# A change to a kernel

A Trainium2 kernel in raw Bass. Each change is traced through the code before it is run; then its result is given, and at the end why.

## The inputs

From the reference program:

~~~python
D_MODEL = 1024
BATCH = 1
SEQ = 1024
DEPTH = 1
DEC_BATCH = 8
DEC_SEQ = 1
PAST_LEN = 1024
PAGE_SIZE = 128
MIX_W = D_MODEL
LRU_W = MIX_W // 2
LRU_BLOCKS = 8
LRU_BW = LRU_W // LRU_BLOCKS
CONV_W = 4
LRU_C = 8.0
N_HEADS = 8
HEAD_DIM = (MIX_W - LRU_W) // N_HEADS
ATT_W = N_HEADS * HEAD_DIM
N_KV_HEADS = 2
KV_GROUP = N_HEADS // N_KV_HEADS
ROT_DIM = HEAD_DIM // 4
ROPE_THETA = 500000.0
IDX_HEADS = 4
IDX_DIM = 64
TOPK_MAX = 256
Q_BLOCK = 128
D_FF = -(-8 * D_MODEL // (3 * 256)) * 256
EPS = 1e-6
IN_SIZES = (LRU_W, LRU_W, ATT_W, N_KV_HEADS * HEAD_DIM, N_KV_HEADS * HEAD_DIM,
            IDX_HEADS * IDX_DIM, IDX_DIM, IDX_HEADS)
IN_W = sum(IN_SIZES)
kernel_name = 'hymba_rglru_dsa_decode_step'
~~~

The reference program's inputs, by name, type and shape:

~~~text
x_prompt: float32 [1, 1024, 1024]
x_sample: float32 [8, 1, 1024]
cache_k: float32 [1, 80, 128, 2, 64]
cache_v: float32 [1, 80, 128, 2, 64]
cache_ik: float32 [1, 80, 128, 64]
state_h: float32 [1, 8, 512]
state_conv: float32 [1, 8, 3, 512]
page_table: int32 [8, 8]
c_prompt: float32 [1, 1024]
c_sample: float32 [8, 1024]
ada_w: float32 [1, 1024, 6144]
ada_b: float32 [1, 6144]
ln1_g: float32 [1, 1024]
w_in: float32 [1, 1024, 2116]
conv_w: float32 [1, 4, 512]
conv_b: float32 [1, 512]
lru_wa: float32 [1, 8, 64, 64]
lru_ba: float32 [1, 512]
lru_wx: float32 [1, 8, 64, 64]
lru_bx: float32 [1, 512]
lru_lambda: float32 [1, 512]
q_norm_g: float32 [1, 64]
k_norm_g: float32 [1, 64]
gn_lru_g: float32 [1, 512]
gn_att_g: float32 [1, 512]
w_out: float32 [1, 1024, 1024]
ln2_g: float32 [1, 1024]
w_gate: float32 [1, 1024, 2816]
w_up: float32 [1, 1024, 2816]
w_down: float32 [1, 2816, 1024]
~~~

## The kernel

This version passes the check below. Parts that the changes do not touch are left out, as marked.

~~~python
from contextlib import ExitStack
import numpy as np
import concourse.bass as bass
from concourse import mybir
P = 128
ALU = mybir.AluOpType
ACT = mybir.ActivationFunctionType
AX = mybir.AxisListType
F32 = mybir.dt.float32
F32R = mybir.dt.float32r
BF16 = mybir.dt.bfloat16
I32 = mybir.dt.int32
D = 1024
KD = D // P
T = 1024
NB = 8
NTOK = T + NB
NCH = 3
CW = NTOK // NCH
TAIL = CW - NB
# ... lines 21 to 23 left out
LT = LRU // P
# ... lines 25 to 31 left out
PG = 8
NPOOL = 80
NKEY = PG * P + 1
# ... lines 35 to 51 left out
NPAIR = NB // 2
# ... lines 53 to 61 left out
SLOTS = 3
U_ALL = U_FFN + FB * UPB
S_OFF = {}
_o = 0
for _i in range(FIRST_SEL, NTT):
    S_OFF[_i] = _o
    _o += P * (_i + 1)
S_DEC = _o
S_ALL = _o + NKEY
SEL = [(i, P, P * (i + 1), S_OFF[i]) for i in range(FIRST_SEL, NTT)] + [(NTT, NB, NKEY, S_DEC)]
NSEL = len(SEL)
SEL_ACT = 4
KEY_BITS = 32
def score_banks(i, g):
# ... lines 76 to 84 stand in the diff
ADA = 12
ADA_1 = 4
ADA_ORDER = (2, 3, 0, 1) + tuple(range(4, ADA))
HT = T // 2
ACT_NORM = (1, 4, 6)
NG = NTT * NKV
AHEAD = 2
NLG = (AHEAD + 1) * GRP
def tile_of(n):
    return n // NKV
def first_item(n):
    return 2 + key_count(n) + min(n + 1, NG - 2)
def q_item(n):
    return n if n < 2 else 2 + key_count(n - 2) + (n - 2)
# ... lines 99 to 106 left out
def unit_bit(u):
    return UNIT_BIT[u]
# ... lines 109 to 112 left out
def build(nc, a, o):
    ctx = ExitStack()
    with ctx:
        def sb(name, shape, dt=F32):
            return ctx.enter_context(nc.sbuf_tensor(name, shape, dt))
        def sem(name):
            return ctx.enter_context(nc.semaphore(name))
# ... lines 120 to 130 left out
        nsp = sb("nsp", [P, 4, LT])
# ... lines 132 to 134 left out
        keyK = sb("keyK", [P, NSEL], I32)
        keyC = sb("keyC", [P, NSEL], I32)
        keyXs = [sb(f"keyX{i}", [P, NSEL], I32) for i in range(2)]
        keyX = keyXs[0]
        keyM = sb("keyM", [P, NSEL], I32)
        keep = sb("keep", [P, NSEL], I32)
        keyN = sb("keyN", [P, NSEL], I32)
        keyL = sb("keyL", [P, 2, NSEL], I32)
        negb = sb("negb", [P, 1])
        cnt = sb("cnt", [P, NSEL])
# ... lines 145 to 156 left out
        RH, RP = base, base + 2 * KD * NTOK * 4
        size = 2 * KD * NTOK * 4 + 146688 + 1024
        ctx.enter_context(nc.sbuf_tensor("arena", [P, size // 4], F32))
        def at(name, shape, off, dt=F32):
            return nc.alloc_sbuf_tensor_at(name, shape, dt, offset=off)
        A_X = RP + 27328
        hH = at("hH", [P, KD, NTOK], RH, F32R)
        hL = at("hL", [P, KD, NTOK], RH + KD * NTOK * 4, F32R)
        xin = at("xin", [P, NTT, D], RH)
# ... lines 166 to 169 left out
        xhat = at("xhat", [P, KD, NTOK], RH)
        adaS = [at("ada_scale", [P, KD, 1024], RP), at("ada_shift", [P, KD, 1024], RH + KD * NTOK * 4)]
# ... lines 172 to 204 left out
        IPG = RP + 130304
        ipg = [at(f"ipg{i}", [P, PG, P], IPG + 4096 * i) for i in range(NPAIR)]
        ikb = [at(f"ikb{i}", [P, PG * P], RP + 8192 if i == 0 else IPG + 4096 * (i - 1)) for i in range(NPAIR)]
        reld = at("reld", [32, PG * P], IPG)
        sqh = [at(f"squares{j}", [P, ALLT, (h1 - h0) * HD], off) for j, ((h0, h1), off) in
               enumerate(zip(PHASE_HEADS, (IPG, IPG + 4608, Q5 + 16576)))]
        rth = [at(f"rotary{j}", [P, 4, ALLT * (h1 - h0) * HALF], off) for j, ((h0, h1), off) in
               enumerate(zip(PHASE_HEADS, (IPG + 13824, IPG, Q5 + 25792)))]
        bits = at("bits", [P, 62], RP + 15872, I32)
        bounds = at("bounds", [P, NSEL], RP + 16128)
        junk = at("junk", [P, S_ALL], RP + 27648, BF16)
        eqb = at("eqb", [P, NKEY], RP + 29760)
        preb = at("preb", [P, NKEY], RP + 33920)
        xr = at("xr", [P, LT, NTOK + 3], Q5)
        gel = at("gel", [P, LT, NTOK], Q5 + 16576)
        adb = at("adb", [P, KD, 512], IPG)
        mrowb = [at(f"mrowb{i}", [P, 256], off) for i, off in enumerate((RP + 38304, RP + 146688))]
        kT = at("kT", [P, NKV, 2, T], RH, F32R)
        stk = at("stk", [P, NH, 2, HD], RH + 16384)
        qT = at("qT", [P, NLG, P], RH + 20480, F32R)
        lg = [at(f"lg{i}", [P, T], off) for i, off in
              enumerate([RH + 26624 + 4096 * i for i in range(9)] + [RP + 27648, RP + 31744, RING + 32768])]
        pT = [at(f"pT{i}", [P, GRP * P], Q5 + 2048 * i) for i in range(4)]
# ... lines 228 to 234 stand in the diff
        vpg = [at(f"vpg{i}", [P, PG, P], off) for i, off in
               enumerate([Q5 + 8192, Q5 + 12288, Q5, Q5 + 4096] + [IPG + 4096 * i for i in range(4)])]
        kbT = [at(f"kbT{i}", [P, NKEY], RP + 39744 + 4160 * i) for i in range(2)]
        dlg = at("dlg", [64, NKEY], RP + 48064)
        dpT = at("dpT", [P, PG * 64 + 32], RP + 52192)
        qb = at("qb", [P, NB, 72], RP + 54368)
        knew = at("knew", [P, NB], RP + 56672)
        ptl = at("ptl", [NB, 96], RP + 56704)
        ddg = at("ddg", [64, 64], RP + 57088)
        pvS = at("pvS", [P, 2 * P], RP + 57344)
        gsq = at("gsq", [P, KD, NTOK], RH)
        nr = [at("nr0", [P, NTOK], RP + 22976), at("nr1", [P, NTOK], RP + 18432)]
        gss = at("gss", [P, LT, NB], Q5 + 14880)
        sqs = at("sqs", [P, KD, NB], Q5 + 15008)
        dgg = [at(f"dgg{g}", [P, ALLT, P], RH + 33024 + 16512 * g) for g in range(2)]
        mixH = at("mixH", [P, KD, NTOK], RH, F32R)
        mixL = at("mixL", [P, KD, NTOK], RH + KD * NTOK * 4, F32R)
        h2H = at("h2H", [P, KD, NTOK], RH, F32R)
        h2L = at("h2L", [P, KD, NTOK], RH + KD * NTOK * 4, F32R)
# ... lines 254 to 261 left out
        yo = [at(f"yo{i}", [P, D], RH + 4096 * i) for i in range(ALLT)]
        ps = ctx.enter_context(nc.psum_tensor("ps", [P, 8, 512], F32))
        spill = nc.dram_tensor("x_feature_major", (P, KD, NTOK), F32).ap()
        def wide(b):
            return ps[:, b:b + 3, 0:CW]
        def cols(ap):
            return ap.rearrange("p (c n) -> p c n", c=NCH)
# ... lines 269 to 273 left out
        s_ada = [sem(f"ada_loaded{i}") for i in range(ADA_1)]
# ... lines 275 to 277 left out
        s_nsp = sem("softplus_ready")
        s_adp = sem("ada_product")
        s_row = sem("ada_row_evacuated")
        s_modk = sem("ada_columns")
# ... lines 282 to 320 left out
        s_ivp = [sem(f"index_then_v_pages_loaded{i}") for i in range(NPAIR)]
# ... lines 322 to 326 left out
        s_diq = sem("decode_index_query")
        s_diw = sem("decode_index_query_laid_out")
        s_dnk = sem("decode_new_key_product")
        s_dnr = sem("decode_new_key_relu")
        s_dsc = sem("decode_scores")
        s_thr = sem("threshold_ready")
        s_sgn = sem("signs_summed")
        s_kept = sem("kept_keys_marked")
        s_sel = sem("selection_done")
        s_wr = [sem(f"unit_loaded{i}") for i in range(SLOTS)]
        s_wH = sem("unit_high")
        s_wL = sem("unit_low")
        s_un = sem("unit_used")
        s_lev = sem("lru_evacuated")
# ... lines 341 to 347 stand in the diff
        s_lt = sem("lasts_transposed")
        s_lte = sem("lasts_evacuated")
        s_kl = sem("k_low")
        s_kt = sem("k_transposed")
# ... lines 352 to 358 stand in the diff
        s_pn = sem("probs_scaled")
        s_bt = sem("bank_transposed")
        s_bte = sem("bank_evacuated")
        s_pv = sem("key_block_mixed")
        s_hd = sem("heads_placed")
        s_dqt = sem("decode_q_transposed")
        s_dqe = sem("decode_q_evacuated")
        s_dkt = sem("decode_keys_transposed")
        s_dke = sem("decode_keys_evacuated")
        s_dlg = sem("decode_logits")
        s_dmx = sem("decode_max")
        s_dex = sem("decode_exp")
        s_dpn = sem("decode_probs")
        s_dpt = sem("decode_probs_transposed")
# ... lines 373 to 415 left out
        def _(sp):
# ... lines 417 to 443 left out
            def index_pages(b):
                for g in range(PG):
                    page = sp.value_load(pt_sb[0:1, b * PG + g:b * PG + g + 1], min_val=0, max_val=NPOOL - 1)
                    sp.dma_start(ipg[b // 2][:, g, (b % 2) * HD:(b % 2 + 1) * HD],
                                 a["cache_ik"][0][bass.ds(page, 1), :, :].rearrange("a s d -> (a s) d")
                                 ).then_inc(s_ivp[b // 2], 16)
# ... lines 450 to 481 left out
            def load_ada(j):
                if j > ADA_1:
# ... lines 484 to 495 left out
            load_ada(ADA_1)
            for u in range(SLOTS, 6):
                load_lru(u)
            load_ada(ADA_1 + 1)
            load_lru(6)
            load_ada(ADA_1 + 2)
            load_lru(7)
            for j in range(ADA_1 + 3, ADA):
                load_ada(j)
            def pages(dst, name, ready, b):
                for g in range(PG):
                    page = sp.value_load(pt_sb[0:1, b * PG + g:b * PG + g + 1], min_val=0, max_val=NPOOL - 1)
                    sp.dma_start(dst[b][:, g, :],
                                 a[name][0][bass.ds(page, 1)].rearrange("a s k d -> (a s) (k d)")
                                 ).then_inc(ready, 16)
            sp.wait_ge(s_qkr, 1)
            sp.dma_start(o["k_prompt"][0, 0].rearrange("(t p) k d -> p t (k d)", p=P),
                         qk[:, 0:NTT, NH * HD:QK]).then_inc(s_kvst, 16)
# ... lines 514 to 520 stand in the diff
                pages(kpg, "cache_k", s_pg, b)
            for b in (4, 5):
                pages(vpg, "cache_v", s_ivp[b // 2], b)
            def load_out(g):
                n = g % KD
                load_unit(U_OUT + g, out_src[:, :, n * P:(n + 1) * P])
            for g in range(SLOTS):
                sp.wait_ge(s_dkt, g + 1)
                load_out(g)
            sp.wait_ge(s_hd, NG)
            sp.dma_start(xT[:, 0:3, :], spill[:, 0:3, :]).then_inc(s_spill, 16)
            for b in range(2, 4):
                pages(vpg, "cache_v", s_ivp[b // 2], b)
            for g in range(SLOTS, 6):
# ... lines 535 to 577 left out
        def _(pool):
# ... lines 579 to 584 left out
            z_, acc_, z2 = sp2[:, 1, :], sp2[:, 2, :], nsp[:, 2, :]
# ... lines 586 to 597 left out
            pool.tensor_tensor(acc_, acc_, nsp[:, 3, :], ALU.add)
            pool.drain()
            pool.tensor_scalar(nsp[:, 0, :], acc_, -C_LRU, None, ALU.mult)
            pool.tensor_scalar(nsp[:, 1, :], acc_, C_LRU, None, ALU.mult)
            pool.drain().then_inc(s_nsp, 1)
# ... lines 603 to 659 left out
            def conv(c):
                acc, tmp, new = gel[:, 2, :], gel[:, 3, :], xr[:, c, 3:3 + NTOK]
# ... lines 662 to 664 left out
                pool.tensor_copy(lasts[:, 36 + c:48:4], xr[:, c, T:T + 3])
                pool.tensor_copy(lasts[:, 48 + c:80:4], xr[:, c, 3 + T:3 + NTOK])
                pool.tensor_scalar(acc[:, 0:T], xr[:, c, 0:T], cw[0], vec[:, V_CB + c:V_CB + c + 1], ALU.mult, ALU.add)
                pool.tensor_scalar(acc[:, T:NTOK], cst[:, :, 0, c], cw[0], vec[:, V_CB + c:V_CB + c + 1],
                                   ALU.mult, ALU.add)
                for i in range(1, 3):
                    pool.tensor_scalar(tmp[:, 0:T], xr[:, c, i:i + T], cw[i], None, ALU.mult)
# ... lines 672 to 691 left out
            pool.memset(xr[:, :, 0:3], 0.0)
# ... lines 693 to 716 left out
        def _(act):
            A = nc.scalar.activation
            act.wait_ge(s_c, 16 * 3)
            A(c_si[:], c_in[:], ACT.Silu).then_inc(s_csi, 1)
            act.wait_ge(s_clr, 1)
            A(sqj[0:NB, :], xs_in[:], ACT.Square, accum_out=ssq[0:NB, NTT:ALLT])
            act.drain()
            for i in range(NTT):
                act.wait_ge(s_x[i], 16)
                A(sqj[:], xin[:, i, :], ACT.Square, accum_out=ssq[:, i:i + 1])
# ... lines 727 to 729 left out
            A(ssq[:], ssq[:], ACT.Sqrt).then_inc(s_rt, 1)
            act.wait_ge(s_mte, 3)
            A(sp2[:, 0, :], sp2[:, 0, :], ACT.Exp, scale=-1.0).then_inc(s_exl, 1)
            def ada_row(j, rows):
                act.wait_ge(s_adp, j + 1)
                if j >= 2:
                    act.wait_ge(s_modk, j - 1)
# ... lines 737 to 748 left out
            def normed_high(m):
                hf, k = m // KD, m % KD
                tok = slice(hf * HT, (hf + 1) * HT)
                if k in ACT_NORM:
                    if m >= 4:
                        act.wait_ge(s_l, m - 2)
                    A(tt[m % 4][:], xhat[:, k, tok], ACT.Identity, bias=mod[:, k, 0:1], scale=g1p[:, k, 0:1])
# ... lines 756 to 775 left out
            def scores_relu(i, h0=0, h1=IH):
                w = P * (i + 1)
                for h in range(h0, h1):
# ... lines 779 to 783 left out
                    A(relu[g % 2][:, 0:w], ps[:, b0:b1, :].rearrange("p b n -> p (b n)")[:, 0:w],
# ... lines 785 to 808 left out
            A(nkey[:], ps[0:32, 6, 0:1], ACT.Relu).then_inc(s_dnr, 1)
# ... lines 810 to 823 left out
            A(reld[:], ps[0:32, 6:8, :].rearrange("p b n -> p (b n)"), ACT.Relu).then_inc(s_dir, 1)
# ... lines 825 to 841 left out
            def signs(r):
                act.wait_ge(s_thr, r + 1)
                for n in range(SEL_ACT, NSEL):
                    i, m, w, off = SEL[n]
                    ins = A(junk[0:m, off:off + w], score[0:m, off:off + w], ACT.Sign, scale=-1.0,
                            bias=keyXs[r % 2][0:m, n:n + 1].bitcast(F32), accum_out=cnt[0:m, n:n + 1])
                act.drain().then_inc(s_sgn, 1)
            def unit_evac(u):
                act.wait_ge(s_un, u + 1)
                if u >= 1:
                    act.wait_ge(s_modk, ADA_1 + u)
                bank = 3 * ((u + 1) % 2)
                if u < LT:
                    nc.scalar.copy(cols(xr[:, u, 3:3 + NTOK]), wide(bank))
                else:
                    if u == LT + 2:
                        act.wait_ge(s_xc, LT)
                    A(cols(gel[:, u - LT, :]), wide(bank), ACT.Gelu_apprx_tanh)
                for q in range(4 if u >= 1 else 0):
                    g = 4 * ADA_ORDER[ADA_1 + u - 1] + q
                    A(mod[:, g, :], ps[:, bank + 2, CW + q * 9:CW + q * 9 + 9], ACT.Identity,
# ... lines 863 to 865 left out
            for r in range(KEY_BITS):
# ... lines 867 to 870 left out
                for j, (h0, h1) in enumerate(PHASE_HEADS):
                    if r == PHASE_BIT[j] + 1:
                        act.wait_ge(s_qv, j + 1)
                        A(rstd[:, :, h0:h1], rstd[:, :, h0:h1], ACT.Sqrt).then_inc(s_qr, 1)
                for u in range(NU_LRU):
                    if unit_bit(u) == r:
                        unit_evac(u)
                    if u >= SLOTS and high_bit(u) == r:
                        high(u)
            for u in range(NU_LRU):
                if unit_bit(u) >= KEY_BITS:
                    unit_evac(u)
                    if u + SLOTS < NU_LRU:
                        high(u + SLOTS)
            def gates(c):
                act.wait_ge(s_gp, 2 * c + 1)
                A(cols(ga[c][:]), wide(0), ACT.Sigmoid, bias=vec[:, V_BA + c:V_BA + c + 1]).then_inc(s_gs, 1)
# ... lines 888 to 894 stand in the diff
                               ps[:, 6 + i % 2, :].rearrange("p (k t) -> p k t", k=NKV)).then_inc(s_kte, 1)
            def converted(n):
                i, m, w, off = SEL[n]
# ... lines 898 to 918 stand in the diff
                else:
                    act.wait_ge(s_bt, q_item(2 * i - 1) + 1)
                nc.scalar.copy(stk[:, :, 0, :].bitcast(F32R),
                               qk[:, i, 0:NH * HD].rearrange("p (h d) -> p h d", h=NH)).then_inc(s_qs, 1)
            def q_evac(n):
                act.wait_ge(s_bt, q_item(n) + 1)
                if n > AHEAD:
                    act.wait_ge(s_lg, GRP * (n - AHEAD))
                s = n % (AHEAD + 1)
                nc.scalar.copy(qT[:, GRP * s:GRP * (s + 1), :],
                               ps[:, 4 + q_item(n) % 2, :].rearrange("p (h t) -> p h t", h=GRP)).then_inc(s_bte, 1)
            def exponential(g):
                act.wait_ge(s_lm, g + 1)
                buf = lg[g % NLG][:, 0:P * (tile_of(g // GRP) + 1)]
                A(buf, buf, ACT.Exp, bias=nb[:, g % NLG:g % NLG + 1], scale=-1.0,
                  accum_out=psum_r[:, g % NLG:g % NLG + 1]).then_inc(s_ex, 1)
            def probs_out(n, step):
                item, kb = first_item(n) + step, key_count(n) + step
                act.wait_ge(s_bt, item + 1)
# ... lines 938 to 947 stand in the diff
                exponential(g)
            for n in range(NG):
                i, new = tile_of(n), n + AHEAD
                if new < NG:
                    q_evac(new)
                    if new % NKV == 1 and tile_of(new) + 1 < NTT:
                        q_high(tile_of(new) + 1)
                for step in range(max(GRP + 1, i + 1)):
                    if step <= i:
                        probs_out(n, step)
                    if new < NG and 1 <= step <= GRP:
                        exponential(GRP * new + step - 1)
                if n in CONVERT_AT:
                    converted(2 + CONVERT_AT.index(n))
            def group_square(n):
                if n < LT:
                    A(gsq[:, n, :], gel[:, n, :], ACT.Square).then_inc(s_gsq, 1)
                else:
                    A(gsq[:, n, 0:T].rearrange("p (t n) -> p t n", t=NTT), attT[:, 0:NTT, n - LT, :],
                      ACT.Square).then_inc(s_gsq, 1)
# ... lines 968 to 976 left out
            def group_root(n):
                act.wait_ge(s_gv, n + 1)
                r = (rstd[:, :, 0:2], nr[1][:, T:NTOK])[n]
                A(r, r, ACT.Sqrt).then_inc(s_gr, 1)
# ... lines 981 to 993 left out
            def squared(g):
# ... lines 995 to 1000 left out
                elif g >= 2 * KD + 2:
                    act.wait_ge(s_st2, g - 2 * KD + 1)
                dst = sum2[c][:, 0:w] if n == 0 and c < 2 else nsq[g % 2][:, 0:w]
                A(dst, xT[:, n, t0:t0 + w], ACT.Square).then_inc(s_sq2, 1)
            def root2(c):
                t0, w = OUT_CHUNKS[c]
                act.wait_ge(s_v2, c + 1)
                A(nr2[:, t0:t0 + w], nr2[:, t0:t0 + w], ACT.Sqrt).then_inc(s_r2, 1)
            def normed2_high(c, d):
                t0, w = OUT_CHUNKS[c][0], OUT_PROMPT[c]
                act.wait_ge(s_t2, KD * c + d + 1)
                A(h2H[:, d, t0:t0 + w], n2[d % 2][:, 0:w], ACT.Identity,
# ... lines 1013 to 1040 left out
            A(dlg[:], dlg[:], ACT.Exp, bias=dsm[:, 1:2], scale=SCALE, accum_out=dsm[:, 2:3]).then_inc(s_dex, 1)
# ... lines 1042 to 1060 left out
            A(gss[:], attT[:, NTT, :, 0:NB], ACT.Square).then_inc(s_gsq, 1)
# ... lines 1062 to 1081 left out
            for d in range(KD):
                t0, w = OUT_CHUNKS[2][0], OUT_PROMPT[2]
                act.wait_ge(s_t2, 2 * KD + d + 2)
                A(h2H[:, d, t0:t0 + w], n2[d % 2][:, 0:w], ACT.Identity,
# ... lines 1086 to 1096 left out
            def gate_act(f, par, b, i=None):
# ... lines 1098 to 1101 left out
                A(cols(sg[:]), wide(0), ACT.Silu).then_inc(s_sg, 1)
# ... lines 1103 to 1142 left out
        def _(dve):
            V = nc.vector
            def stt(out, in0, scalar, in1, op0, op1):
                return V.scalar_tensor_tensor(out=out, in0=in0, scalar=scalar, in1=in1, op0=op0, op1=op1)
# ... lines 1147 to 1167 left out
            stt(sp2[:, 0, :], lam, -1.0, lam, ALU.mult, ALU.max).then_inc(s_mte, 1)
            V.tensor_scalar(nsp[:, 3, :], lam, -1.0, 0.0, ALU.mult, ALU.max)
# ... lines 1170 to 1188 left out
            def modulation(g0, bank, ready):
                dve.wait_ge(s_modk, ready)
# ... lines 1191 to 1205 left out
            modulation(0, 7, ADA_1)
# ... lines 1207 to 1229 left out
            V.memset(cnt[:], 0.0)
# ... lines 1231 to 1256 left out
            def scores_added(i, sc):
                w = P * (i + 1)
                for h in range(IH):
# ... lines 1260 to 1262 left out
                    if h == 0:
                        V.tensor_scalar(sc, relu[g % 2][:, 0:w], iw, None, ALU.mult).then_inc(s_sa, 1)
                    else:
                        stt(sc, relu[g % 2][:, 0:w], iw, sc, ALU.mult, ALU.add).then_inc(s_sa, 1)
# ... lines 1267 to 1275 left out
            for n in range(SEL_ACT, NSEL):
# ... lines 1277 to 1305 left out
            for i in range(4, NTT):
                sc = score[:, S_OFF[i]:S_OFF[i] + P * (i + 1)]
                scores_added(i, sc)
                V.tensor_tensor(sc[:, P * i:P * (i + 1)], sc[:, P * i:P * (i + 1)], caus, ALU.add)
# ... lines 1310 to 1315 left out
            def count(op, thr, n0=0, n1=NSEL):
                for n in range(n0, n1):
                    i, m, w, off = SEL[n]
                    V.tensor_scalar(junk[0:m, off:off + w], score[0:m, off:off + w], thr[0:m, n:n + 1].bitcast(F32), 0.0,
                                    op, ALU.add, accum_out=cnt[0:m, n:n + 1])
            def candidates(r):
# ... lines 1322 to 1326 left out
                else:
                    for n, dst in enumerate((dropped[:], raised)):
                        bit = flips[:, 2 * r - 2 + n:2 * r - 1 + n].to_broadcast([P, NSEL])
# ... lines 1330 to 1336 left out
            limit, flips = ps[:, 7, 440:440 + NSEL], ps[:, 7, 448:510].bitcast(I32)
            raised = ps[:, 7, 432:432 + NSEL].bitcast(I32)
# ... lines 1339 to 1342 left out
            def ada_row_late(j):
                dve.wait_ge(s_adp, j + 1)
                dve.wait_ge(s_modk, j)
                for h in range(2):
                    V.tensor_copy(mrowb[h][:], ps[:, 6, 256 * h:256 * h + 256])
                dve.drain().then_inc(s_row, 1)
            for r in range(KEY_BITS):
                candidates(r)
                count(ALU.is_ge, keyXs[r % 2], 0, SEL_ACT)
                dve.drain()
                V.tensor_tensor(keep[:, 0:SEL_ACT], cnt[:, 0:SEL_ACT], limit[:, 0:SEL_ACT], ALU.is_ge)
                for j, (h0, h1) in enumerate(PHASE_HEADS):
                    root = rstd[:, :, h0:h1]
                    if r == PHASE_BIT[j]:
                        dve.wait_ge(s_qsq, j + 1)
                        V.tensor_reduce(root, sqh[j][:].rearrange("p t (h d) -> p t h d", d=HD), AX.X, ALU.add)
                        dve.drain()
                        V.tensor_scalar(root, root, 1.0 / HD, EPS, ALU.mult, ALU.add)
                        dve.drain().then_inc(s_qv, 1)
                    elif r == PHASE_BIT[j] + 2:
# ... lines 1363 to 1369 stand in the diff
                V.tensor_tensor(keep[:, SEL_ACT:], limit[:, SEL_ACT:], cnt[:, SEL_ACT:], ALU.is_ge)
# ... lines 1371 to 1381 stand in the diff
            V.tensor_scalar(keyL[:, 0, :], keyL[:, 0, :], 1, None, ALU.add)
            dve.drain()
            V.tensor_scalar(keyN[:], keyL[:, 0, :], 16, None, ALU.arith_shift_right)
            dve.drain()
            V.tensor_tensor(keyL[:, 1, :], keyL[:, 1, :], keyN[:], ALU.add)
            V.tensor_scalar(keyL[:, 0, :], keyL[:, 0, :], 65535, None, ALU.bitwise_and)
            dve.drain()
            V.tensor_scalar(keyL[:, 1, :], keyL[:, 1, :], 16, None, ALU.logical_shift_left)
            dve.drain()
            V.tensor_tensor(keyC[:], keyL[:, 1, :], keyL[:, 0, :], ALU.bitwise_or)
            dve.drain()
# ... lines 1393 to 1398 stand in the diff
            dve.drain()
            V.copy_predicated(keyK[:, SEL_ACT:], keep[:, SEL_ACT:], keyC[:, SEL_ACT:])
            dve.drain()
            top_mask(keyK)
            V.tensor_tensor(keyX[:], keyK[:], keyM[:], ALU.bitwise_xor)
            dve.drain()
            V.tensor_scalar(keyN[:], keyX[:], 0x7FFFFFFF, None, ALU.bitwise_and)
            V.memset(keyC[:], 0)
            dve.drain()
            V.tensor_scalar(keep[:], keyN[:], float(1 << 23), None, ALU.is_lt)
            dve.drain()
            V.copy_predicated(keyX[:], keep[:], keyC[:])
            dve.drain()
            count(ALU.is_gt, keyX)
            dve.drain()
# ... lines 1414 to 1432 stand in the diff
                V.tensor_tensor(kT[:, :, 1, keys], ps[:, 6 + i % 2, :].rearrange("p (k t) -> p k t", k=NKV),
                                kT[:, :, 0, keys].bitcast(F32), ALU.subtract).then_inc(s_kl, 1)
# ... lines 1435 to 1473 stand in the diff
                V.tensor_tensor_scan(h[:, 0:T], a[:, 0:T], h[:, 0:T], 0.0, ALU.mult, ALU.add)
                dve.drain()
                V.tensor_tensor(h[:, T:NTOK], h[:, T:NTOK], a[:, T:NTOK], ALU.add)
                V.tensor_copy(lasts[:, c:c + 1], h[:, T - 1:T])
                dve.drain()
                V.tensor_copy(lasts[:, 4 + c:36:4], h[:, T:NTOK])
                V.tensor_tensor(gel[:, c, :], gel[:, c, :], h[:], ALU.mult)
                dve.drain().then_inc(s_lh, 1)
                if c == LT - 1:
                    V.tensor_copy(vnew[:], vt[0:NB, NTT, :])
            def q_low(i):
                dve.wait_ge(s_qs, i + 1)
                V.tensor_tensor(stk[:, :, 1, :].bitcast(F32R),
# ... lines 1487 to 1498 left out
                bias = score[:, S_OFF[i]:S_OFF[i] + w] if i >= FIRST_SEL else cmask[:, 2 * P - w:]
                src = ps[:, 2 * (g % 2):2 * (g % 2) + 2, :].rearrange("p b n -> p (b n)")[:, 0:w]
                V.tensor_tensor_reduce(lg[g % NLG][:, 0:w], src, bias, -SCALE, 3.0e38, ALU.add, ALU.min,
                                       accum_out=nb[:, g % NLG:g % NLG + 1]).then_inc(s_lm, 1)
            def inverse(n):
                s = GRP * (n % (AHEAD + 1))
                dve.wait_ge(s_ex, GRP * (n + 1))
                V.reciprocal(pinv[:, s:s + GRP], psum_r[:, s:s + GRP])
            def scaled_probs(g):
                buf = lg[g % NLG][:, 0:P * (tile_of(g // GRP) + 1)]
                V.tensor_scalar(buf, buf, pinv[:, g % NLG:g % NLG + 1], None, ALU.mult).then_inc(s_pn, 1)
            def place(n):
                i, kv = n // NKV, n % NKV
# ... lines 1512 to 1518 stand in the diff
            dve.wait_ge(s_kvst, 96)
            inverse(0)
            dve.drain()
            for h in range(GRP):
                scaled_probs(h)
            for n in range(NG):
                new = n + AHEAD
                if n + 1 < NG:
                    inverse(n + 1)
                    dve.drain()
                for step in range(GRP):
                    if new < NG:
                        masked(GRP * new + step)
                    if n + 1 < NG:
                        scaled_probs(GRP * (n + 1) + step)
                    if step == 1 and n >= 1:
# ... lines 1535 to 1542 stand in the diff
            V.memset(qb[:], 0.0)
            dve.drain()
            dq = ps[:, 7, 0:32].rearrange("p (c b) -> p c b", c=4)
            for c in range(4):
                for par in range(2):
                    h, kv = 2 * c + par, c // 2
                    V.tensor_copy(qb[kv * 64:(kv + 1) * 64, :, h], dq[par * 64:(par + 1) * 64, c, :])
            dve.drain().then_inc(s_dqe, 1)
            V.tensor_copy(knew[:], ps[:, 7, 32:40]).then_inc(s_dqe, 1)
            V.memset(dpT[:, PG * 64:], 0.0)
            V.memset(ptl[:, 64:96], 0.0)
            dve.wait_ge(s_lt, 1)
            V.tensor_copy(lrow[:], ps[0:80, 3, 0:P]).then_inc(s_lte, 1)
            V.memset(samp2[:], 0.0)
# ... lines 1557 to 1574 left out
            def mix_scaled(c, n):
# ... lines 1576 to 1580 left out
                stt(src, src, vec[:, col:col + 1], r, ALU.mult, ALU.mult).then_inc(s_gt, 1)
# ... lines 1582 to 1594 left out
            def residual(g):
# ... lines 1596 to 1601 left out
                stt(xp, ps[:, bank, 0:w], mod[:, 16 + n, 0:1], xp, ALU.mult, ALU.add)
# ... lines 1603 to 1622 left out
            def normed2(c, d):
                t0, w = OUT_CHUNKS[c][0], OUT_PROMPT[c]
                stt(n2[d % 2][:, 0:w], xT[:, d, t0:t0 + w], g1p[:, d, 0:1], nr2[:, t0:t0 + w],
                    ALU.mult, ALU.mult).then_inc(s_t2, 1)
            def normed2_low(c, d):
                t0, w = OUT_CHUNKS[c][0], OUT_PROMPT[c]
                dve.wait_ge(s_h2, KD * c + (c == 2) + d + 1)
                stt(h2L[:, d, t0:t0 + w], n2[d % 2][:, 0:w], mod[:, 24 + d, 0:1],
# ... lines 1631 to 1699 left out
            for c in range(LT):
                stt(attT[:, NTT, c, 0:NB], attT[:, NTT, c, 0:NB], vec[:, V_GA + c:V_GA + c + 1],
# ... lines 1702 to 1753 left out
            def product(f, b, i=None):
# ... lines 1755 to 1759 left out
                V.tensor_tensor(cols(af[:]), wide(3), cols(sg[:]), ALU.mult).then_inc(s_af, 1)
# ... lines 1761 to 1765 left out
            def down_add(q, b, i=None, by_chunk=False):
                n, c = (q % KD, q // KD) if by_chunk else (q // NCH, q % NCH)
                n24 = i * 48 if i is not None else 0
                w = CW if c < 2 else TAIL
                bank = 6 + q % 2 if by_chunk else down_bank(q)
                dve.wait_ge(s_dn, n24 + (24 * b + q + 2))
                xp = xT[:, n, c * CW:c * CW + w]
                if c == 2:
                    V.tensor_tensor(samp2[:, n, :], samp2[:, n, :], ps[:, bank, TAIL:CW], ALU.add)
                stt(xp, ps[:, bank, 0:w], mod[:, 40 + n, 0:1], xp, ALU.mult, ALU.add).then_inc(s_dne, 1)
# ... lines 1776 to 1799 left out
        def _(pe):
# ... lines 1801 to 1833 left out
            def ada_columns(j, rows, bank):
# ... lines 1835 to 1839 left out
                ins.then_inc(s_modk, 1)
# ... lines 1841 to 1902 left out
            def page_keys(p):
                b0 = 2 if p < 2 else 4
                pe.wait_ge(s_ivp[p], 16 * 2 * PG)
# ... lines 1906 to 1987 left out
            def ada_late(j):
                pe.wait_ge(s_ada[0], 16 * (j - ADA_1 + 2))
# ... lines 1990 to 1994 left out
            def ada_columns_late(j, bank, c0):
# ... lines 1996 to 1999 left out
                ins.then_inc(s_modk, 1)
            def unit(u, hi, lo, b0):
                s = u % SLOTS
                for k in range(KD):
                    for c in range(NCH):
                        cc = slice(c * CW, (c + 1) * CW)
                        dst = ps[:, b0 + c, 0:CW]
# ... lines 2007 to 2010 left out
            for u in range(NU_LRU):
# ... lines 2012 to 2018 left out
                else:
                    ada_columns_late(ADA_1 + u - 1, 3 * ((u + 1) % 2) + 2, CW)
                ada_late(ADA_1 + u)
# ... lines 2022 to 2033 left out
            for c in range(LT):
                pe.wait_ge(s_xc, c + 1)
                for gate in range(2):
                    if c == 0:
                        pe.wait_ge(s_lev, NU_LRU)
                    else:
                        pe.wait_ge(s_gs, 2 * c - 1 + gate)
                    for n in range(NCH):
                        ins = mm(ps[:, 3 * gate + n, 0:CW], wbd[:, gate, c, :],
                                 xr[:, c, 3 + n * CW:3 + (n + 1) * CW], start=True, stop=True)
                    ins.then_inc(s_gp, 1)
                if c == 0:
                    ada_columns_late(ADA - 1, 6, 0)
                elif c == 2:
                    pe.wait_ge(s_lmod, 1)
                    keys_turned(0)
# ... lines 2050 to 2056 stand in the diff
                if item >= 2:
                    pe.wait_ge(s_bte, item - 1)
                for h in range(GRP):
                    ins = tr(ps[:, 4 + item % 2, h * P:(h + 1) * P],
                             stk[:, GRP * (n % 2) + h].rearrange("p r d -> p (r d)"), ident)
                ins.then_inc(s_bt, 1)
            def logits(g):
                n = g // GRP
                if g % GRP == 0:
                    pe.wait_ge(s_bte, q_item(n) + 1)
                if g >= 2:
                    pe.wait_ge(s_lm, g - 1)
                for n0, w in halves(P * (tile_of(n) + 1)):
                    dst = ps[:, 2 * (g % 2) + n0 // 512, 0:w]
# ... lines 2071 to 2076 left out
                if k == 0:
                    pe.wait_ge(s_pn, GRP * (n + 1))
                pe.wait_ge(s_bte, item - 1)
                for h in range(GRP):
                    ins = tr(ps[:, 4 + item % 2, h * P:(h + 1) * P],
                             lg[(GRP * n + h) % NLG][:, k * P:(k + 1) * P], ident)
                ins.then_inc(s_bt, 1)
            def mixed(n, k):
                if k == 0 and n >= 2:
                    pe.wait_ge(s_hd, n - 1)
                pe.wait_ge(s_bte, first_item(n) + k + 1)
                heads = pT[(key_count(n) + k) % 4][:].rearrange("p (c r t) -> p r c t", c=2, r=2)
                value = vt[:, k, (n % NKV) * HD:(n % NKV + 1) * HD]
                for par in range(2):
# ... lines 2091 to 2097 stand in the diff
                logits(g)
            behind = None
            for n in range(NG):
                i, new = tile_of(n), n + AHEAD
                if new < NG:
                    q_transposed(new)
                for step in range(max(GRP, i + 1)):
                    if step <= i:
                        transposed(n, step)
                        if behind is not None:
                            mixed(*behind)
                        behind = (n, step)
                    if new < NG and step < GRP:
                        logits(GRP * new + step)
            mixed(*behind)
            pe.wait_ge(s_hd, NG)
            pe.wait_ge(s_sel, NSEL)
            for c, (n0, n) in enumerate(halves(NKEY)):
# ... lines 2116 to 2122 left out
            def decode_logits(b):
                pe.wait_ge(s_dke, 2 * (b + 1))
                for c, (n0, n) in enumerate(halves(NKEY)):
# ... lines 2126 to 2166 left out
            def out_group(g):
# ... lines 2168 to 2181 left out
                for k in range(KD):
                    if n == 0:
                        if c < 2 or k < LT:
                            pe.wait_ge(s_gL, KD * c + k + 1)
                        elif k == LT:
# ... lines 2187 to 2211 left out
            for r in (0, 1):
# ... lines 2213 to 2216 left out
                for h in range(2):
                    pe.wait_ge(s_ivp[2 * r + h], 2 * 16 * PG * 2)
                for g in range(PG):
                    for q in range(4):
                        b = 4 * r + q
                        ins = mm(ps[32 * q:32 * q + 32, 4, r * P:(r + 1) * P],
                                 dpT[:, g * 64 + 8 * b:g * 64 + 8 * b + 32], vpg[b][:, g, :],
# ... lines 2224 to 2242 left out
            def first_units():
                for q, (k0, c) in enumerate(((0, 0), (0, 1), (1, 0), (1, 1), (0, 2), (1, 2))):
                    u = U_FFN + k0
                    s = u % SLOTS
                    cc = slice(c * CW, (c + 1) * CW)
                    dst = ps[:, 3 * k0 + c, 0:CW]
# ... lines 2249 to 2254 left out
                    for k in range(KD):
                        if k == 0:
                            pe.wait_ge(s_l2, (KD, 2 * KD, 2 * KD + 2)[c])
                        elif c == 2 and k0 == 0:
# ... lines 2259 to 2273 left out
            def down(u, par, b, i=None):
# ... lines 2275 to 2280 left out
                for n in range(KD):
                    for c in range(NCH):
                        q = n * NCH + c
                        pe.wait_ge(s_dne, n24 + (24 * b + max(q - 4, 0) + 1))
                        dst = ps[:, down_bank(q), 0:CW]
                        cc = slice(c * CW, (c + 1) * CW)
# ... lines 2287 to 2299 left out
            def y_transposed(i):
# ... lines 2301 to 2305 left out
                for hf in range(2):
                    if 3 <= i < 3 + Y_SPLIT:
                        pe.wait_ge(s_yea, 2 * (i - 3) + hf + 1)
                    elif i >= 3 + Y_SPLIT:
# ... lines 2310 to 2318 left out
            for q in range(24):
                n, c = q % KD, q // KD
                pe.wait_ge(s_dne, 24 * (FB - 1) + max(q - 1, 0) + 1)
                for f in range(2):
                    hi, lo = (wH[u % SLOTS], wL[u % SLOTS]) if f == 0 else (wlast[1], wlast[2])
                    dst, cc = ps[:, 6 + q % 2, 0:CW], slice(c * CW, (c + 1) * CW)
# ... lines 2325 to 2328 left out
                if q in Y_AFTER:
                    y_transposed(Y_AFTER.index(q))
            for i in range(len(Y_AFTER), ALLT):
                y_transposed(i)
_INS = ['x_prompt', 'x_sample', 'cache_k', 'cache_v', 'cache_ik', 'state_h', 'state_conv', 'page_table',
# ... lines 2334 to 2379 left out
~~~

## The check

Each version is built for the chip and then run in the instruction-level simulator with its race detector on. The run must end, and the outputs must be finite and agree with the reference within bounds. A version can fail by a data race, a semaphore race, a deadlock, NaN or inf, wrong values, a read of memory that it has not written, or a refusal by the build. The simulator fills memory that was never written with NaN and refuses most reads of bytes that still belong to an earlier tile. The race detector takes semaphore waits and drains, with what follows from them, as order. Queue order serves between TensorE's matmuls and transposes, except in the row-tile case below; on another engine it does not order a compute instruction's write after an earlier compute instruction's read, whatever the distance. It also counts as data races, when nothing orders them, two engines on one PSUM bank and 32-partition quadrant, reads included; two matmuls from different row tiles of one tiling mode into one bank and quadrant; and two Pool instructions in which different Q7 cores both read or both write the same 16 partitions, the cores being counted from each operand's start partition. A wait on an engine's compute instruction covers its earlier compute instructions. Most reads of SBUF or PSUM bytes last written under another tensor's name are refused, padding included.

## Change 1, to the kernel above

~~~diff
--- before.py
+++ after.py
@@ -76,9 +76,10 @@
     return (2 + g % 2, 3 + g % 2) if i < 4 else (2 * (g % 2), 2 * (g % 2) + 2)
 PHASE_BIT = (8, 14, 20)
 PHASE_HEADS = ((NH, NH + NKV), (0, NH // 2), (NH // 2, NH))
-UNIT_BIT = (20, 22, 25, 27, 30, 32, 32, 32)
+UNIT_BIT = (20, 22, 25, 28, 31, 32, 32, 32)
 SCAN_AT = (1, 3, 5, 7)
-CONVERT_AT = (3, 5, 7, 9, 11)
+CONVERT_AT = (3, 5, 7, 9, 13)
+TIE_AT = ((2, 4, 6, 8), (9, 10, 11, 12))
 Y_SPLIT = 5
 Y_AFTER = (10, 13, 17, 19, 21)
 DN_BANKS = (6, 7, 0, 1, 2)
@@ -228,7 +229,10 @@
         cmask = at("cmask", [P, 2 * P], RP + 35840)
         ga = [at(f"decay{c}", [P, NTOK], RING + 4128 * c) for c in range(LT)]
         gg = [at(f"input{c}", [P, NTOK], RING + 4128 * (LT + c) if c < LT - 1 else IPG) for c in range(LT)]
-        gt = [at(f"root{c}", [P, NTOK], RH + 20480 + 4128 * c) for c in range(LT)]
+        gt = [at(f"root{c}", [P, NCH, T], RH + 26624 + 4096 * NCH * c)[:, :, T // 2:T // 2 + CW] for c in range(LT - 1)]
+        gt.append(at(f"root{LT - 1}", [P, NCH, CW], IPG + 4128)[:])
+        late_eq = at("late_eq", [P, NKEY], IPG + 8256)
+        late_pre = at("late_pre", [P, NKEY], IPG + 12384)
         lrow = at("lrow", [80, P], RP + 58400)
         attT = at("attT", [P, ALLT, LT, P], RP)
         kpg = [at(f"kpg{i}", [P, PG, P], RING + 4096 * slot) for i, slot in enumerate((2, 0, 1, 7, 3, 4, 5, 6))]
@@ -341,7 +345,8 @@
         s_xc = sem("conv_done")
         s_gp = sem("gate_product")
         s_gs = sem("gate_sigmoid")
-        s_ga = sem("decay_ready")
+        s_gx = sem("lru_input_gated")
+        s_a2 = sem("decay_squared")
         s_lu = sem("lru_root_input")
         s_lq = sem("lru_root")
         s_lh = sem("lru_tile_done")
@@ -352,7 +357,6 @@
         s_kte = sem("k_evacuated")
         s_qs = sem("q_stack_high")
         s_ql = sem("q_stack_low")
-        s_cm = sem("causal_mask_laid_out")
         s_lg = sem("logits_ready")
         s_lm = sem("logits_masked")
         s_ex = sem("exponentials_ready")
@@ -514,7 +518,11 @@
             sp.dma_start(o["k_sample"][0].rearrange("b t k d -> (b t) (k d)"),
                          qk[0:NB, NTT, NH * HD:QK]).then_inc(s_kvst, 16)
             sp.wait_ge(s_lu, LT)
-            for b in (0, 1, 6, 7):
+            for b in range(2):
+                pages(vpg, "cache_v", s_ivp[b // 2], b)
+            sp.wait_ge(s_kept, NSEL)
+            sp.wait_ge(s_lh, LT - 1)
+            for b in (6, 7):
                 pages(vpg, "cache_v", s_ivp[b // 2], b)
             sp.wait_ge(s_lh, LT)
             for b in range(NB):
@@ -888,7 +896,7 @@
                 act.wait_ge(s_gp, 2 * c + 2)
                 A(cols(gg[c][:]), wide(3), ACT.Sigmoid, bias=vec[:, V_BX + c:V_BX + c + 1]).then_inc(s_gs, 1)
                 act.drain()
-                A(gt[c][:], ga[c][:], ACT.Tanh, scale=nsp[:, 1, c:c + 1])
+                A(gt[c], cols(ga[c][:]), ACT.Tanh, scale=nsp[:, 1, c:c + 1])
             def keys_high(i):
                 act.wait_ge(s_kt, i + 1)
                 nc.scalar.copy(kT[:, :, 0, 2 * i * P:2 * (i + 1) * P],
@@ -898,21 +906,6 @@
                 act.wait_ge(s_kept, n + 1)
                 sc = score[0:m, off:off + w]
                 A(sc, sc, ACT.Identity, scale=-NEG, bias=negb[0:m, :]).then_inc(s_sel, 1)
-            act.wait_ge(s_nsp, 1)
-            gates(0)
-            gates(1)
-            gates(2)
-            keys_high(0)
-            gates(3)
-            keys_high(1)
-            keys_high(2)
-            act.drain()
-            for c in range(LT):
-                A(ga[c][:], ga[c][:], ACT.Exp, scale=nsp[:, 0, c:c + 1]).then_inc(s_ga, 1)
-            keys_high(3)
-            for c in range(LT):
-                act.wait_ge(s_lu, c + 1)
-                A(gt[c][:], gt[c][:], ACT.Sqrt).then_inc(s_lq, 1)
             def q_high(i):
                 if i == 0:
                     act.wait_ge(s_qkr, 1)
@@ -938,10 +931,33 @@
                 if kb >= 4:
                     act.wait_ge(s_pv, kb - 3)
                 nc.scalar.copy(pT[kb % 4][:], ps[:, 4 + item % 2, :]).then_inc(s_bte, 1)
+            def decay_squared(c):
+                act.wait_ge(s_gx, c + 1)
+                A(xr[:, c, 3:3 + NTOK], ga[c][:], ACT.Square).then_inc(s_a2, 1)
+            act.wait_ge(s_nsp, 1)
+            gates(0)
+            gates(1)
             q_high(0)
+            gates(2)
+            keys_high(0)
+            gates(3)
+            keys_high(1)
+            keys_high(2)
+            act.drain()
+            for c in range(LT):
+                A(ga[c][:], ga[c][:], ACT.Exp, scale=nsp[:, 0, c:c + 1])
+            keys_high(3)
+            act.drain()
+            decay_squared(0)
+            decay_squared(1)
             q_evac(0)
+            decay_squared(2)
+            decay_squared(3)
             q_evac(1)
             q_high(1)
+            for c in range(LT):
+                act.wait_ge(s_lu, c + 1)
+                A(gt[c], gt[c], ACT.Sqrt).then_inc(s_lq, 1)
             converted(0)
             converted(1)
             for g in range(AHEAD * GRP):
@@ -1363,7 +1379,7 @@
                         dve.wait_ge(s_qr, j + 1)
                         V.reciprocal(root, root)
                         dve.drain().then_inc(s_qi, 1)
-                for u in range(LT + 1):
+                for u in range(LT):
                     if unit_bit(u) + 1 == r:
                         ada_row_late(ADA_1 + u)
                 dve.wait_ge(s_sgn, r + 1)
@@ -1371,11 +1387,11 @@
                 dve.drain()
                 V.copy_predicated(keyXs[(r + 1) % 2][:], keep[:], raised).then_inc(s_thr, 1)
                 dve.drain()
+            ada_row_late(ADA_1 + 4)
             V.tensor_scalar(keyM[:], keyX[:], 31, -2147483648, ALU.arith_shift_right, ALU.bitwise_or)
             dve.drain()
             V.tensor_tensor(keyK[:], keyX[:], keyM[:], ALU.bitwise_xor)
             dve.drain()
-            ada_row_late(ADA_1 + 5)
             V.tensor_scalar(keyL[:, 0, :], keyK[:], 65535, None, ALU.bitwise_and)
             V.tensor_scalar(keyL[:, 1, :], keyK[:], 16, None, ALU.arith_shift_right)
             dve.drain()
@@ -1393,6 +1409,7 @@
             top_mask(keyC)
             V.tensor_tensor(keyX[:], keyC[:], keyM[:], ALU.bitwise_xor)
             dve.drain()
+            ada_row_late(ADA_1 + 5)
             count(ALU.is_ge, keyX, SEL_ACT)
             dve.drain()
             V.tensor_scalar(keep[:, SEL_ACT:], cnt[:, SEL_ACT:], float(TOPK), None, ALU.is_ge)
@@ -1414,19 +1431,27 @@
             V.tensor_scalar(cnt[:], cnt[:], -1.0, float(TOPK), ALU.mult, ALU.add)
             dve.drain()
             ada_row_late(ADA_1 + 6)
-            def ties(n):
+            def tie_step(n, step):
                 i, m, w, off = SEL[n]
                 thr = keyX[0:m, n:n + 1].bitcast(F32)
                 sc = score[0:m, off:off + w]
-                e, p = eqb[0:m, 0:w], preb[0:m, 0:w]
-                V.tensor_scalar(e, sc, thr, None, ALU.is_equal)
-                dve.drain()
-                V.tensor_tensor_scan(p, e, e, 0.0, ALU.add, ALU.max)
-                dve.drain()
-                stt(e, p, cnt[0:m, n:n + 1], e, ALU.is_le, ALU.mult)
-                dve.drain()
-                stt(sc, sc, thr, e, ALU.is_gt, ALU.add)
-                dve.drain().then_inc(s_kept, 1)
+                e, p = (eqb, preb) if n < 2 else (late_eq, late_pre)
+                e, p = e[0:m, 0:w], p[0:m, 0:w]
+                if step == 0:
+                    V.tensor_scalar(e, sc, thr, None, ALU.is_equal)
+                    dve.drain()
+                elif step == 1:
+                    V.tensor_tensor_scan(p, e, e, 0.0, ALU.add, ALU.max)
+                    dve.drain()
+                elif step == 2:
+                    stt(e, p, cnt[0:m, n:n + 1], e, ALU.is_le, ALU.mult)
+                    dve.drain()
+                else:
+                    stt(sc, sc, thr, e, ALU.is_gt, ALU.add)
+                    dve.drain().then_inc(s_kept, 1)
+            def ties(n):
+                for step in range(4):
+                    tie_step(n, step)
             def keys_low(i):
                 dve.wait_ge(s_kte, i + 1)
                 keys = slice(2 * i * P, 2 * (i + 1) * P)
@@ -1435,39 +1460,22 @@
             ties(0)
             ties(1)
             ada_row_late(ADA_1 + 7)
+            dve.wait_ge(s_modk, ADA)
             ties(2)
-            ties(3)
-            dve.wait_ge(s_modk, ADA)
             g0 = 4 * ADA_ORDER[ADA - 1]
             V.tensor_tensor(mod[:, g0:g0 + 4, :], ps[:, 6, 0:4 * (1 + NB)].rearrange("p (g b) -> p g b", b=1 + NB),
                             vec[:, V_ADA + g0:V_ADA + g0 + 4].unsqueeze(2).to_broadcast([P, 4, 1 + NB]), ALU.add)
             dve.wait_ge(s_lev, NU_LRU)
             dve.drain().then_inc(s_lmod, 1)
-            ties(4)
-            keys_low(0)
-            ties(5)
-            keys_low(1)
-            ties(6)
             V.memset(cmask[:, 0:P], 0.0)
             V.tensor_copy(cmask[:, P:2 * P], caus)
-            dve.drain().then_inc(s_cm, 1)
+            dve.drain()
             def gated(c):
                 dve.wait_ge(s_gs, 2 * c + 2)
-                V.tensor_tensor(gg[c][:], gg[c][:], xr[:, c, 3:3 + NTOK], ALU.mult)
-            keys_low(2)
-            for c in range(LT):
-                gated(c)
-            dve.drain()
-            for c in range(LT):
-                dve.wait_ge(s_ga, c + 1)
-                V.tensor_tensor(xr[:, c, 3:3 + NTOK], ga[c][:], ga[c][:], ALU.mult)
+                V.tensor_tensor(gg[c][:], gg[c][:], xr[:, c, 3:3 + NTOK], ALU.mult).then_inc(s_gx, 1)
+            def rooted(c):
+                V.tensor_tensor(cols(gg[c][:]), cols(gg[c][:]), gt[c], ALU.mult)
                 dve.drain()
-                stt(gt[c][:], xr[:, c, 3:3 + NTOK], 1.0, gt[c][:], ALU.add, ALU.mult).then_inc(s_lu, 1)
-            keys_low(3)
-            for c in range(LT):
-                dve.wait_ge(s_lq, c + 1)
-                V.tensor_tensor(gg[c][:], gg[c][:], gt[c][:], ALU.mult)
-            dve.drain()
             def scan(c):
                 a, h = ga[c], gg[c]
                 V.tensor_tensor(a[:, T:NTOK], a[:, T:NTOK], stT[:, c:32:4], ALU.mult)
@@ -1512,7 +1520,20 @@
                 dve.wait_ge(s_pv, key_count(n + 1))
                 V.tensor_copy(attT[:, i, 2 * kv:2 * kv + 2, :],
                               ps[:, 6 + n % 2, 0:2 * P].rearrange("p (c t) -> p c t", c=2)).then_inc(s_hd, 1)
+            gated(0)
+            ties(3)
+            gated(1)
+            keys_low(0)
+            ties(4)
+            gated(2)
+            keys_low(1)
             q_low(0)
+            gated(3)
+            keys_low(2)
+            keys_low(3)
+            for c in range(LT):
+                dve.wait_ge(s_a2, c + 1)
+                stt(gt[c], cols(xr[:, c, 3:3 + NTOK]), 1.0, gt[c], ALU.add, ALU.mult).then_inc(s_lu, 1)
             for g in range(AHEAD * GRP):
                 masked(g)
             q_low(1)
@@ -1535,8 +1556,14 @@
                         place(n - 1)
                 if new < NG and new % NKV == 1 and tile_of(new) + 1 < NTT:
                     q_low(tile_of(new) + 1)
+                if n < LT:
+                    dve.wait_ge(s_lq, n + 1)
+                    rooted(n)
                 if n in SCAN_AT:
                     scan(SCAN_AT.index(n))
+                for t in range(2):
+                    if n in TIE_AT[t]:
+                        tie_step(5 + t, TIE_AT[t].index(n))
             place(NG - 1)
             dve.drain()
             dve.wait_ge(s_dqt, 1)
@@ -2050,7 +2077,6 @@
             for i in range(1, NTT // 2):
                 keys_turned(i)
             pe.wait_ge(s_kl, NTT // 2)
-            pe.wait_ge(s_gs, 2 * LT)
             def q_transposed(n):
                 item = q_item(n)
                 pe.wait_ge(s_ql, tile_of(n) + 1)
@@ -2091,7 +2117,7 @@
                     ins = mm(ps[par * HD:(par + 1) * HD, 6 + n % 2, 0:2 * P], value, heads[:, par],
                              start=(k == 0), stop=(k == tile_of(n)))
                 ins.then_inc(s_pv, 1)
-            pe.wait_ge(s_cm, 1)
+            pe.wait_ge(s_gs, 2 * LT)
             q_transposed(0)
             q_transposed(1)
             for g in range(AHEAD * GRP):
~~~

### Trace

1. The diff, hunk by hunk.
 - Constants: `UNIT_BIT` moves units 3 and 4 to bits 28 and 31; `CONVERT_AT` ends in 13; `TIE_AT` is new.
 - Buffers: `gt[0..2]` become slices inside the `lg` range, `gt[3]` is IPG+4128, and `late_eq`/`late_pre` are new.
 - Semaphores: `s_ga` and `s_cm` go; `s_gx` and `s_a2` come.
 - SP: V pages 6 and 7 wait for `s_kept` 7 and `s_lh` 3.
 - ACT: Tanh goes into the `gt` view, `decay_squared` is new, and `q_high(0)`, `q_evac` and the Sqrts are reordered.
 - DVE: late ada rows move, ties split into steps, and `gated`, `rooted` and `keys_low` are re-spread.
 - PE: the `s_gs` wait moves down and the `s_cm` wait goes.

2. Unit bits. The DVE loop over `range(LT)` emits rows at r = 21, 23, 26 and 29. Unit 4 would need r = 32, and `ada_row_late(ADA_1 + 4)` after the loop supplies it. ACT evacuates unit 4 at r = 31 and waits `s_modk` 8, which needs row 7, emitted at r = 29. `signs(31)`, which DVE's last trip waits for, depends on r = 30's threshold, and unit 4's evacuation does not hold a row that DVE needs earlier. Rows 8, 9, 10 and 11 follow in order, each with `dve.wait_ge(s_modk, j)`, so `mrowb` and bank 6 are reused in step. The body of `high_bit` is left out, so where unit 7's `high` lands cannot be read; the later loop's `high(u + SLOTS)` right after `unit_evac(u)` shows the intended pairing.

3. Addresses of `gt`. CW = 344, T = 1024. `gt[c]` chunk j starts at RH+26624+12288c+4096j+2048 and takes 1376 bytes, which is bytes 2048–3424 of `lg[3c+j]`. The largest range ends within RH+63488, inside RH's 66048. Does `masked` write those bytes while roots live there? Groups n = 0..7 are tiles 0–3, at most 512 columns, or bytes 0–2048. Tile 4 (2560 bytes) is first written for new = 8, at n = 6. `rooted(2)`, the last use of the shared range, is at n = 2 and drains. Reads by Exp and the transposes also stay within the written width, so no byte under a root name is read as `lg`.

4. What held RH+26624..63488 before? `hH` and `hL` fill RH up to 66048 until PE's last unit. ACT's first Tanh follows `act.wait_ge(s_gp, 2 * c + 2)`, and the gate matmuls come after all units in PE order, where MATMULs complete in program order as the Trainium skill's TensorE page says. `q_high(0)`, writing `stk` at RH+16384, follows `gates(1)` and inherits that wait. `qT` (RH+20480..26624) no longer meets any root.

5. The IPG area. `gg[3]` is 0–4128, `gt[3]` 4128–8256, `late_eq` 8256–12356, `late_pre` 12384–16484. IPG is RP+130304, so `late_pre` ends at RP+146788 while `mrowb[1]` starts at RP+146688: a 100-byte overlap. Does it hurt? Only columns from 1000 up meet it, that is entries n = 5 and 6 (w = 1024 and 1025). PE's last read of `mrowb` is `ada_columns_late(ADA - 1, 6, 0)`, and DVE has `dve.wait_ge(s_modk, ADA)` before `ties(2)`. The scan writes the columns before they are read as `late_pre`. The arena ends at RP+147712, so nothing runs out of bounds.

6. `adb` fills IPG..IPG+16384. `ties(2)` follows `ada_row_late(ADA_1 + 7)`, which waits `s_adp` 12, the last product from `adb`. ACT's write of `gt[3]` follows `s_gp` 8, later in PE order. Closed.

7. Pages against these buffers. `vpg[6]` begins at IPG+8192 and touches the last 64 bytes of `gt[3]`, plus `late_eq`; `vpg[7]` meets `late_pre`. SP waits `s_kept` 7, raised by a DVE drain at n = 12, long after `rooted(3)` at n = 3. `vpg[4]`, `vpg[5]` and the `kpg` pages follow `sp.wait_ge(s_lh, LT)`, after `scan(3)` at n = 7. `vpg[0]` and `vpg[1]` cover Q5+8192..16384, part of `xr`; their wait `s_lu` 4 follows DVE's last `xr` read and ACT's Square.

8. The LRU chain. `gated(c)` waits `s_gs` 2c+2 and raises `s_gx`; ACT then squares `ga` into `xr[c]`. PE's and DVE's reads of `xr[c]` are covered by `s_gp` and `s_gx`, Pool's through `s_xc`. `ga` goes Tanh, `act.drain()`, Exp, `act.drain()`, Square, so each same-engine hazard has a drain. DVE's stt waits `s_a2` c+1, which also covers Tanh's output; ACT's Sqrt waits `s_lu`; `rooted(n)` waits `s_lq` n+1. `gg` from `gated` reaches `rooted(0)` after the drains around `inverse`. `scan` runs at n = 1, 3, 5 and 7, each after its root at 0, 1, 2 and 3, and `ga` is finished because all of `s_a2` was awaited. Dropping `s_ga` loses no order. The product remains (a²+1)·tanh under the root, then times the gated input.

9. Shapes. `cols` turns 1032 into [3, 344]; `gt` has the same view, and all are SBUF fp32 on partitions 0–127. Legal for Activation and Vector.

10. `s_cm` removed. `cmask` (RP+35840..36864) overlaps the bytes that `ties(1)` used of `preb` (up to RP+35968). It is written after `ties(1)` and `ties(2)`, drained, and read only by DVE's `masked`. PE's first bank 4 write follows `s_gs` 8 and `s_ql` 1; banks 6 and 7 are freed by `pe.wait_ge(s_kl, NTT // 2)`, whose `keys_low` waited for `keys_high`.

11. Deadlock around the keys. ACT's `keys_high(2)` and `(3)` may need `keys_low(0)` and `(1)`; on DVE these wait only `s_gs` 4 and 6 and `s_kte` 1 and 2. `q_low(0)` needs `q_high(0)`, already before `gates(2)`. `keys_low(3)` precedes the `s_a2` waits, so PE reaches `q_transposed(0)` and `q_evac(0)` can finish before `decay_squared(2)`. No cycle.

12. Late ties. Entry 5 takes its steps at n = 2, 4, 6, 8 and entry 6 at 9–12, all on DVE with drains, so sharing `late_eq` is safe. ACT's `converted(5)` at n = 9 waits `s_kept` 6 (DVE n = 8); `converted(6)` at 13 waits 7 (n = 12). DVE at n = 8 needs `s_ex` 40, issued by ACT at n = 7. Tile 7's bias is first needed at n = 12, after `converted(5)`; tile 4's at n = 6, after `converted(2)` at n = 3. `cnt` and `keyX` have no later printed writer. SP's long wait holds back only decode loads.

13. Weighing. The riskiest new accesses are the roots inside `lg` and `late_pre` over `mrowb[1]`; the first is closed by tile 4 starting at n = 6 after `rooted`, the second by `dve.wait_ge(s_modk, ADA)`. What remains open is only the unprinted `high_bit`. The forecast is that it passes.

Verdict before the run: it passes the check (chance of passing: 85 in 100).

### Result

The version passed the check.

## Why change 1 passed

A near version deadlocked:

~~~text
DeadlockException: Deadlock detected!
simulate(): machine quiescent with 38 timeline(s) still parked — deadlock:
  core 0 I-1217: parked on SemWait { wait: SyncWait { sync_type: semaphore, id: 120, ant_name: Some("ada_product"), wait_mode: sem_ge_imm, wait_value: Some(10), wait_reg: None }, receive_overhead_ns: 0 }
  core 0 I-3484: parked on SemWait { wait: SyncWait { sync_type: semaphore, id: 185, ant_name: Some("unit_high"), wait_mode: sem_ge_imm, wait_value: Some(9), wait_reg: None }, receive_overhead_ns: 35 }
[cut]
~~~

From that version to this one:

~~~diff
--- before.py
+++ after.py
@@ -1380,5 +1380,5 @@
                         V.reciprocal(root, root)
                         dve.drain().then_inc(s_qi, 1)
-                for u in range(LT + 1):
+                for u in range(LT):
                     if unit_bit(u) + 1 == r:
                         ada_row_late(ADA_1 + u)
@@ -1388,4 +1388,5 @@
                 V.copy_predicated(keyXs[(r + 1) % 2][:], keep[:], raised).then_inc(s_thr, 1)
                 dve.drain()
+            ada_row_late(ADA_1 + 4)
             V.tensor_scalar(keyM[:], keyX[:], 31, -2147483648, ALU.arith_shift_right, ALU.bitwise_or)
             dve.drain()
~~~

The change moves unit 4 to bit 31. The place that could most easily break is its modulation row. A row is copied inside the selection loop only where `unit_bit(u) + 1 == r`, and `range(KEY_BITS)` stops at r = 31. For u = 4 the test needs r = 32, which never comes. Before the change the bit was 30, so `range(LT + 1)` caught it at r = 31.

The near version kept `range(LT + 1)` and had no other call, so row 8 was never copied. The next call, `ada_row_late(ADA_1 + 5)`, has j = 9 and begins with `dve.wait_ge(s_adp, j + 1)`: the printed wait on `ada_product` for 10 fits this one, though the message names no engine and the waits in SP's `load_ada` are left out. PE runs `ada_columns_late(ADA_1 + u - 1, ...)` for row 8 before `ada_late(ADA_1 + u)` issues product 9. It likely stuck on the missing row there, in a body left out. The wait on `unit_high` for 9 is likely downstream; the message does not name its engine.

Here `ada_row_late(ADA_1 + 4)` directly after the loop copies row 8, and rows 9, 10 and 11 follow in order. The rule comes from the code: every row must be emitted once, in order, whatever the loop bound.

On a chip. No chip run of this version is shown, and a pass in the simulator leaves that open.

The trace in hindsight. The forecast was right. Step 2 decided it: "Unit 4 would need r = 32", supplied by the call after the loop. The 100-byte overlap (RP+146688 to RP+146788), columns from 1000 up, `s_ex` 40 at n = 8 and tile 4 at n = 6 all recount. Steps 2, 5, 11 and 12 leaned on left-out bodies: `high_bit`, `ada_columns_late`, `keys_turned` and the start of `masked`. The pass settles the open doubt over `high_bit` for the simulator.

To carry over. When an event is keyed to a loop index plus an offset, and the change moves its index, check that the sum still falls inside the loop's range. If it does not, find the call after the loop that supplies it, before the next wait on the same semaphore chain.
